# A change to a kernel

A Trainium2 kernel in Tile. Each change is traced through the code before it is run; then its result is given, and at the end why.

## The inputs

From the reference program:

~~~python
D_MODEL = 1024
BATCH = 1
SEQ = 512
DEPTH = 2
N_HEADS_A = 4
HEAD_DIM_A = 128
WIDTH_A = N_HEADS_A * HEAD_DIM_A
CONV_A = 4
CHUNK = 64
SSM_WIDTH = 512
SSM_GROUP = 16
N_GROUPS = SSM_WIDTH // SSM_GROUP
SSM_STATE = 64
D_IN_AB = 4 * WIDTH_A + 2 * N_HEADS_A + SSM_WIDTH
D_MIX_AB = WIDTH_A + SSM_WIDTH
POOL_WINDOWS = (2, 4, 8, 16)
POOL_GROUP = D_MODEL // len(POOL_WINDOWS)
MEM_LEN = 256
N_HEADS_X = 4
HEAD_DIM_X = D_MODEL // N_HEADS_X
D_FF = 2816
CONV_FFN = 3
RMS_EPS = 1e-6
N_EVEN = (DEPTH + 1) // 2
N_ODD = DEPTH // 2
kernel_name = "hybrid_deltanet_s5_pool_decoder"
~~~

The reference program's inputs, by name, type and shape:

~~~text
x: float32 [1, 512, 1024]
mem: float32 [1, 256, 1024]
norm_mix_g: float32 [2, 1024]
norm_xa_g: float32 [2, 1024]
norm_ffn_g: float32 [2, 1024]
norm_mem_g: float32 [1024]
norm_final_g: float32 [1024]
w_in_ab: float32 [1, 1024, 2568]
conv_qkv_a: float32 [1, 4, 1536]
a_log_a: float32 [1, 4]
dt_bias_a: float32 [1, 4]
onorm_g_a: float32 [1, 128]
ssm_lambda_re: float32 [1, 32, 64]
ssm_lambda_im: float32 [1, 32, 64]
ssm_b_re: float32 [1, 32, 64, 16]
ssm_b_im: float32 [1, 32, 64, 16]
ssm_c_re: float32 [1, 32, 16, 64]
ssm_c_im: float32 [1, 32, 16, 64]
ssm_d: float32 [1, 32, 16]
ssm_log_dt: float32 [1, 32]
w_glu_b: float32 [1, 512, 512]
b_glu_b: float32 [1, 512]
w_out_ab: float32 [1, 1024, 1024]
pool_w: float32 [1, 4, 256, 256]
pool_scale: float32 [1, 1024]
xa_wq: float32 [2, 1024, 1024]
xa_wkv: float32 [2, 1024, 2048]
xa_wo: float32 [2, 1024, 1024]
ffn_w_up: float32 [2, 1024, 5632]
ffn_conv: float32 [2, 3, 5632]
ffn_w_down: float32 [2, 2816, 1024]
~~~

## The kernel

This version passes the check below. Parts that the changes do not touch are left out, as marked.

~~~python
import math
from contextlib import ExitStack
import numpy as np
import concourse.bass as bass
import concourse.bacc as bacc
import concourse.tile as tile
from concourse import mybir
from concourse.bass_utils import run_bass_kernel_spmd
from concourse.masks import make_identity
F32 = mybir.dt.float32
F32R = mybir.dt.float32r
I32 = mybir.dt.int32
# ... lines 13 to 18 left out
MEM = 256
# ... lines 20 to 23 left out
EPS = 1e-6
# ... lines 25 to 32 left out
    SMALL[_n] = (_c, _w)
    _c += _w
NSMALL = _c
class Net:
    def __init__(self, tc, A, ctx):
        self.tc, self.nc, self.A = tc, tc.nc, A
        nc = self.nc
# ... lines 40 to 46 stand in the diff
        self.rp = P("rp", 2)
# ... lines 48 to 53 stand in the diff
        nc.scalar.dma_start(self.small, A["small"])
        self.ident = self.cp.tile([128, 128], F32, name="ident")
        make_identity(nc, self.ident)
        self.ones = self.cp.tile([128, 128], F32, name="ones")
        nc.gpsimd.memset(self.ones, 1.0)
    def sm(self, name, i=0, n=1):
        o, w = SMALL[name]
        return self.small[:, o + i : o + i + n]
    def nm(self, s):
        self.n += 1
        return f"{s}_{self.n}"
# ... lines 65 to 71 stand in the diff
    def _prep(self, i):
        nc = self.nc
        src = self.units[i]
        n = src.shape[1]
        raw = self.wp.tile([128, n], F32, tag="raw", bufs=3, name=self.nm("raw"))
        nc.sync.dma_start(raw, src)
        H = self.wp.tile([128, n], F32R, tag="wh", bufs=4, name=self.nm("wh"))
        L = self.wp.tile([128, n], F32R, tag="wl", bufs=4, name=self.nm("wl"))
        nc.scalar.copy(H, raw)
        nc.vector.tensor_tensor(L, raw, H.bitcast(F32), ALU.subtract)
# ... lines 82 to 91 left out
        (wh, wl), (xh, xl) = w, x
        mm(ps, wh, xh, start=start, stop=False)
        mm(ps, wh, xl, start=False, stop=False)
        mm(ps, wl, xh, start=False, stop=stop)
    def split_from(self, src, s="hl", shape=(128, T)):
        H = self.t(F32R, s + "h", shape)
        L = self.t(F32R, s + "l", shape)
        self.nc.scalar.copy(H, src)
        self.nc.vector.tensor_tensor(L, src, H.bitcast(F32), ALU.subtract)
        return H, L
    def rsqrt(self, v, n, s="rs"):
        nc = self.nc
        y = self.tiny(n, s)
        t = self.tiny(n, s + "t")
        hv = self.tiny(n, s + "v")
        nc.vector.tensor_scalar(y.bitcast(I32), v.bitcast(I32), 1, None, ALU.logical_shift_right)
        nc.vector.tensor_scalar(y.bitcast(I32), y.bitcast(I32), -1.0, float(0x5F3759DF), ALU.mult, ALU.add)
        nc.vector.tensor_scalar_mul(hv, v, -0.5)
        for _ in range(3):
            nc.vector.tensor_mul(t, y, y)
            nc.vector.tensor_mul(t, t, hv)
            nc.vector.scalar_tensor_tensor(y, t, 1.5, y, ALU.add, ALU.mult)
        return y
    def norm_begin(self, gname, gi, n=T):
        return dict(g=gname, gi=gi, n=n, hl=[], acc=None, cnt=0, last=None)
    def norm_tile(self, N, x, split=True, hl=None):
# ... lines 118 to 121 left out
        if split:
            g = self.sm(N["g"], N["gi"] * KT + k)
            H, L = hl or (self.t(F32R, "xh", (128, n)), self.t(F32R, "xl", (128, n)))
            nc.scalar.activation(H, x, AF.Copy, scale=g)
            nc.vector.scalar_tensor_tensor(L, x, g, H.bitcast(F32), ALU.mult, ALU.subtract)
            N["hl"].append((H, L))
# ... lines 128 to 137 left out
    def norm_end(self, N, eps=EPS, div=D):
        nc = self.nc
        nt = N["n"] // 128
        ps = self.psum("ss")
        for c in range(nt):
            nc.tensor.matmul(ps[:, c : c + 1], N["acc"][:, c * 128 : (c + 1) * 128], self.ones[:, 0:1], start=True, stop=True)
        v = self.tiny(nt, "ms")
        nc.vector.tensor_scalar(v, ps[:, :nt], 1.0 / div, eps, ALU.mult, ALU.add)
        N["r"] = self.rsqrt(v, nt)
        return N["r"]
    def row(self, r, cols, s="rB", sb=True):
        nc = self.nc
        ps = self.psum("row")
        for j, c in enumerate(cols):
            nc.tensor.matmul(ps[:, j * 128 : (j + 1) * 128], r[:, c : c + 1].to_broadcast([128, 128]), self.ident, start=True, stop=True)
# ... lines 153 to 156 left out
        nc.scalar.copy(B, ps[:, :n])
        return B
    def sel_const(self):
        self.sel = self.cp.tile([128, 32], F32R, name="sel")
        self.nc.vector.memset(self.sel.bitcast(F32), 0.0)
        for i in range(3):
            p = slice(32 * i, 32 * i + 32)
            self.nc.scalar.copy(self.sel[p, :], self.ident[p, p])
    def rows3(self, r, n):
        nc = self.nc
        v = nc.vector
        R = self.rp.tile([128, 128], F32, tag="R3", name=self.nm("R3"))
        v.memset(R, 0.0)
        t = self.tiny(n, "r3")
        part = lambda i: R[:, 32 * i : 32 * i + n]
        v.tensor_copy(part(0).bitcast(F32R), r)
        v.tensor_tensor(t, r, part(0), ALU.subtract)
        v.tensor_copy(part(1).bitcast(F32R), t)
        v.tensor_tensor(part(2).bitcast(F32R), t, part(1), ALU.subtract)
        ps = self.psum("R3")
        nc.tensor.transpose(ps[:, :128], R, self.ident)
        RT = self.rp.tile([128, 128], F32R, tag="RT", name=self.nm("RT"))
        nc.scalar.copy(RT, ps[:, :128])
        return RT
    def rowr(self, RT, cols):
        ps = self.psum("row")
        for j, c in enumerate(cols):
            self.nc.tensor.matmul(ps[:, j * 128 : (j + 1) * 128], self.sel[:, c : c + 1].to_broadcast([128, 128]), RT, start=True, stop=True)
        return ps
    def kv(self, out):
        nc = self.nc
        N = self.norm_begin("g_mem", 0, MEM)
        for q in range(2):
            H4, L4 = (self.zp.tile([128, 4, MEM], F32R, tag="z", name=self.nm("mz")) for _ in range(2))
# ... lines 191 to 197 left out
        r = rB = None
        for m in range(KT):
            w = self.w()
            ps = self.psum("kp")
            for k in range(KT):
                sl = slice(k * 128, (k + 1) * 128)
                self.mm3(ps[:, :MEM], (w[0][:, sl], w[1][:, sl]), N["hl"][k], k == 0, k == KT - 1)
                if k == 3 or (k == 7 and m != 1):
                    yield
# ... lines 207 to 211 left out
            if m == 1:
                rB = self.row(r, (0, 1))
# ... lines 214 to 216 left out
            for mm, pp in todo:
                if mm % 2 == 0:
                    tmp, H2, L2 = (self.t(d, q, (128, 2, MEM)) for d, q in ((F32, "kt"), (F32R, "kh"), (F32R, "kl")))
                e = mm % 2
                nc.vector.tensor_tensor(tmp[:, e, :], pp[:, :MEM], rB, ALU.mult)
                nc.scalar.copy(H2[:, e, :], tmp[:, e, :])
                nc.vector.tensor_tensor(L2[:, e, :], tmp[:, e, :], H2[:, e, :].bitcast(F32), ALU.subtract)
                ks.append((H2[:, e, :], L2[:, e, :]))
            if m == 1:
                yield
        for nb in range(2):
            pss = [self.psum("vp") for _ in range(2)]
            for q in range(4):
                w = self.w()
                for kk in range(2):
# ... lines 232 to 237 left out
                    if k < 7:
                        yield
            for mt in range(2):
                H = self.t(F32R, "vh")
                L = self.t(F32R, "vl")
                nc.scalar.activation(H, pss[mt], AF.Copy, scale=r[:, mt : mt + 1])
                nc.vector.scalar_tensor_tensor(L, pss[mt], r[:, mt : mt + 1], H.bitcast(F32), ALU.mult, ALU.subtract)
                vs.append((H, L))
            yield
    def attention(self, x, N, kv, after):
        nc = self.nc
        ks, vs = kv
        r16 = self.tp.tile([128, 4], F32, tag="r16", bufs=2, name=self.nm("r16"))
        os_ = []
        qs, ptok = {}, {}
        def Q(h):
            qs[h] = []
            for d in range(2):
                qs[h].append(self.split_from(self.proj_ps(N), "q"))
# ... lines 257 to 259 left out
        def S(h):
            ptok[h] = []
            ssum = self.tiny(4, "sum")
            for tp in range(2):
                ps = self.psum("sc", (128, 2, 256))
                for i in range(2):
                    c = 2 * tp + i
# ... lines 267 to 270 left out
                mx = self.tiny(2, "mx")
                nc.vector.reduce_max(mx, ps, AX.X)
                nb = self.tiny(2, "nb")
# ... lines 274 to 281 left out
            for c in range(4):
                pp = ptok[h][c // 2][:, c % 2, :]
# ... lines 284 to 316 left out
    def proj_residual(self, x, hl, after, lead, stages):
# ... lines 318 to 320 left out
        def part(m, a, b):
            if m not in pss:
                pss[m] = (self.w(), self.psum("op"))
# ... lines 324 to 332 left out
        for b in stages:
            for m in range(lead):
                part(m, a, b)
                if b < n:
                    yield
            a = b
        for m in range(lead, KT):
            part(m, 0, n)
            yield
    def ffn(self, l, x, N, after):
        nc = self.nc
        rB = None
        hid = []
        def up(j, half):
            return self.proj_ps(N)
        def taps(j, half, ps):
            h = self.t(F32, "h")
            nc.vector.tensor_tensor(h, ps, rB, ALU.mult)
# ... lines 351 to 353 left out
            nc.scalar.activation(a, h, AF.Copy, scale=cw(2))
            nc.vector.scalar_tensor_tensor(a[:, 1:], h[:, : T - 1], cw(1), a[:, 1:], ALU.mult, ALU.add)
            nc.vector.scalar_tensor_tensor(a[:, 2:], h[:, : T - 2], cw(0), a[:, 2:], ALU.mult, ALU.add)
            if half == 0:
                nc.scalar.activation(a, a, AF.Silu)
            return a
        def join(g, v):
            nc.vector.tensor_tensor(g, g, v, ALU.mult)
            hid.append(self.split_from(g, "f"))
        for gi, (j0, j1) in enumerate(GROUPS):
            hid.clear()
            for j in range(j0, j1):
                p0 = up(j, 0)
                if rB is None:
                    r = self.norm_end(N)
                    p1 = up(j, 1)
                    rB = self.row(r, range(4))
# ... lines 371 to 379 left out
    def pool_mixer(self, x, N, bg):
        nc = self.nc
        ws = [self.w(), self.w()]
        def mm(m):
            gi, e = m // 2, m % 2
            w = ws[gi // 2]
            ps = self.psum("pl")
# ... lines 387 to 392 left out
        self.run(bg, 3)
        rB = self.row(r, range(4))
        order = (0, 1, 6, 7, 4, 5, 2, 3)
        for m in order:
# ... lines 397 to 401 left out
            nc.vector.tensor_tensor(z, pss[m], rB, ALU.mult)
            cur, sh = z, 1
            while sh < win:
# ... lines 405 to 407 left out
                nc.scalar.copy(s[:, :sh], cur[:, :sh])
# ... lines 409 to 411 left out
            nc.vector.scalar_tensor_tensor(d, cur, 1.0 / win, z, ALU.mult, ALU.subtract)
            nc.vector.scalar_tensor_tensor(x[m], d, self.sm("pool_scale", m), x[m], ALU.mult, ALU.add)
            self.run(bg, 2)
    def run(self, bg, n=None):
        while n is None or n > 0:
            if next(bg, bg) is bg:
                return
            if n is not None:
                n -= 1
# ... lines 421 to 427 left out
    def final(self, x, N, out):
        nc = self.nc
        rB = self.row(self.norm_end(N), range(4))
        for m in range(KT):
            o = self.t(F32, "fo")
            nc.vector.scalar_tensor_tensor(o, x[m], self.sm("g_final", m), rB, ALU.mult, ALU.mult)
            nc.sync.dma_start(out[m], o)
    def exp_tiny(self, x, n, em1=False):
        nc = self.nc
        v = nc.vector
        xc, k, r, p = (self.tiny(n, s) for s in ("ex", "ek", "er", "ep"))
        v.tensor_scalar(xc, x, -87.0, 87.0, ALU.max, ALU.min)
        v.tensor_scalar(k, xc, 1.4426950408889634, 12582912.0, ALU.mult, ALU.add)
        v.tensor_scalar(k, k, 12582912.0, None, ALU.subtract)
        v.scalar_tensor_tensor(r, k, -0.693359375, xc, ALU.mult, ALU.add)
        v.scalar_tensor_tensor(r, k, 2.12194440e-4, r, ALU.mult, ALU.add)
        v.tensor_scalar_mul(p, r, 1.0 / 5040)
        for c in (720.0, 120.0, 24.0, 6.0, 2.0, 1.0):
            v.scalar_tensor_tensor(p, p, 1.0 / c, r, ALU.add, ALU.mult)
        v.tensor_scalar(xc.bitcast(I32), k, 127.0, 8388608.0, ALU.add, ALU.mult)
        o = self.tiny(n, "eo")
        if em1:
            v.tensor_mul(o, p, xc)
            v.scalar_tensor_tensor(o, xc, -1.0, o, ALU.add, ALU.add)
        else:
            v.scalar_tensor_tensor(o, p, 1.0, xc, ALU.add, ALU.mult)
        return o
    def log1p_tiny(self, e, n):
        v = self.nc.vector
        s, z, p = (self.tiny(n, q) for q in ("ls", "lz", "lp"))
# ... lines 458 to 477 left out
    def proj_ps(self, N):
        w = self.w()
        ps = self.psum("in")
        for k in range(KT):
            sl = slice(k * 128, (k + 1) * 128)
            self.mm3(ps, (w[0][:, sl], w[1][:, sl]), N["hl"][k], k == 0, k == KT - 1)
        return ps
    def scaled(self, ps, rB, s):
        h = self.t(F32, s)
        self.nc.vector.tensor_tensor(h, ps, rB, ALU.mult)
        return h
    def proj_in(self, N, rB, s):
        return self.scaled(self.proj_ps(N), rB, s), rB
    def conv_silu(self, h, ci):
        nc = self.nc
        a = self.t(F32, "cv")
        cw = lambda i: self.sm("conv", ci * 4 + i)
        nc.scalar.activation(a, h, AF.Copy, scale=cw(3))
        for sh in (1, 2, 3):
            nc.vector.scalar_tensor_tensor(a[:, sh:], h[:, : T - sh], cw(3 - sh), a[:, sh:], ALU.mult, ALU.add)
        nc.scalar.activation(a, a, AF.Silu)
        return a
    def sumsq(self, tiles, s):
        nc = self.nc
        ps = self.psum(s)
        for h, x in enumerate(tiles):
            sq = self.t(F32, "sq")
            nc.scalar.activation(sq, x, AF.Square)
            for c in range(4):
                nc.tensor.matmul(ps[:, h * 4 + c : h * 4 + c + 1], sq[:, c * 128 : (c + 1) * 128], self.ones[:, 0:1], start=True, stop=True)
        return ps
    def mixer0(self, N, kv_out):
        nc = self.nc
        v = nc.vector
        CS = [slice(c * 128, (c + 1) * 128) for c in range(4)]
        b3 = lambda t: t.rearrange("p (c s) -> p c s", c=4)
        wba = self.mp.tile([128, KT, 8], F32, name="wba")
        nc.scalar.dma_start(wba, self.A["wba"].rearrange("p (k c) -> p k c", c=8))
        wb = self.zp.tile([128, KT, 128], F32R, tag="z", name="wb")
# ... lines 517 to 522 stand in the diff
        rB = self.row(r, range(4))
        kT = [self.conv_silu(self.scaled(kps[h], rB, "k"), 4 + h) for h in range(2)]
        psb = self.psum("ba")
        for k in range(KT):
            for i in range(2):
# ... lines 528 to 535 stand in the diff
        bt = self.tiny(32, "bt").rearrange("p (c j) -> p c j", c=4)
        v.tensor_copy(bt, psb[:, :, 32:40])
        v.tensor_tensor(bt, bt, psb[:, :, 0:8], ALU.add)
        ba = self.mp.tile([128, 32], F32, name="ba")
        v.tensor_tensor(ba.rearrange("p (j c) -> p c j", c=4), bt, r.rearrange("p (c o) -> p c o", o=1).to_broadcast([128, 4, 8]), ALU.mult)
        z = self.tiny(16, "z")
        for h in range(4):
            v.tensor_scalar(z[:, h * 4 : h * 4 + 4], ba[:, 16 + h * 4 : 20 + h * 4], self.sm("dt_bias", h), None, ALU.add)
        ein = self.tiny(36, "ein")
        v.tensor_scalar_mul(ein[:, 0:16], ba[:, 0:16], -1.0)
        na = self.tiny(16, "na")
        v.tensor_scalar_mul(na, z, -1.0)
        v.tensor_tensor(ein[:, 16:32], z, na, ALU.min)
        v.tensor_copy(ein[:, 32:36], self.sm("a_log", 0, 4))
        eo = self.exp_tiny(ein, 36)
        beta = self.mp.tile([128, 16], F32, name="beta")
        v.tensor_scalar(beta, eo[:, 0:16], 1.0, None, ALU.add)
        v.reciprocal(beta, beta)
        lp = self.log1p_tiny(eo[:, 16:32], 16)
# ... lines 555 to 566 stand in the diff
        G3 = self.mp.tile([128, 48], F32, name="G3")
        v.tensor_copy(G3[:, 0:16], psg[:, 0:16])
# ... lines 569 to 591 stand in the diff
            d = self.t(F32, "dec")
            for c in range(4):
# ... lines 594 to 600 stand in the diff
            for c in range(4):
                nc.tensor.transpose(ps[:, CS[c]], vT[h][:, CS[c]], self.ident)
            x1 = self.t(F32, "bv")
            for c in range(4):
                hc = 4 * h + c
                nc.scalar.activation(x1[:, CS[c]], ps[:, CS[c]], AF.Copy, scale=beta[:, hc : hc + 1])
# ... lines 607 to 627 stand in the diff
            Kb.append(kb)
            v.tensor_tensor(kb, kh, ps, ALU.mult)
        def amat(h):
            ps = self.psum("At")
            for c in range(4):
                nc.tensor.matmul(ps[:, CS[c]], KhT[h][:, CS[c]], Kb[h][:, CS[c]], start=True, stop=True)
            a = self.t(F32, "At")
            v.tensor_tensor(a, ps, decT[h], ALU.mult)
            At.append(a)
            for b in range(4):
                o = Zin[32 * b : 32 * b + 32, :, 4 * h : 4 * h + 4]
                i = b3(a)[32 * b : 32 * b + 32, :, 32 * b : 32 * b + 32]
                nc.scalar.copy(o.rearrange("p t c -> p c t"), i)
# ... lines 641 to 746 stand in the diff
                E = self.t(F32, "E")
                nc.gpsimd.tensor_tensor(b3(E), b3(At[h]), self.mk[:, lev : lev + 1, :].to_broadcast([128, 4, 128]), ALU.mult)
                ps = self.psum("Y")
                for c in range(4):
                    nc.tensor.matmul(ps[:, CS[c]], E[:, CS[c]], Xl[h][:, CS[c]], start=True, stop=True)
                Y = self.t(F32, "Y")
                nc.scalar.copy(Y, ps)
                Ys.append(Y)
            return Ys
        def Xstage(lev, Ys):
            for h in range(4):
                p2 = self.psum("Xu")
                for c in range(4):
                    nc.tensor.matmul(p2[:, CS[c]], Ys[h][:, CS[c]], Xu[h][:, CS[c]], start=True, stop=True)
                if lev == 0:
                    p1 = self.psum("Xl")
                    for c in range(4):
# ... lines 764 to 778 stand in the diff
            for c in range(4):
                nc.tensor.matmul(ps[:, CS[c]], Xu[h][:, CS[c]], bV[h][:, CS[c]], start=True, stop=True)
            a = self.t(F32, "U")
            nc.scalar.copy(a, ps)
            U.append(a)
            ps = self.psum("W")
            for c in range(4):
                nc.tensor.matmul(ps[:, CS[c]], Kbg[h][:, CS[c]], Xu[h][:, CS[c]], start=True, stop=True)
# ... lines 787 to 794 stand in the diff
            if c:
                self.run(bg, 1)
                pw = self.psum("wS")
                for h in range(4):
                    nc.tensor.matmul(pw[:, CS[h]], WT[h][:, CS[c]], S[:, CS[h]], start=True, stop=True)
                vn = self.t(F32, "vn")
                for h in range(4):
                    v.tensor_tensor(vn[:, CS[h]], U[h][:, CS[c]], pw[:, CS[h]], ALU.subtract)
                vns = [vn[:, CS[h]] for h in range(4)]
            else:
                vns = [U[h][:, CS[0]] for h in range(4)]
            self.run(bg, 1)
            if c < 3:
                pS = self.psum("S")
                for h in range(4):
                    nc.tensor.matmul(pS[:, CS[h]], Kbar[h][:, CS[c]], vns[h], start=True, stop=True)
# ... lines 811 to 813 left out
                else:
                    for h in range(4):
                        hc = 4 * h + c
                        v.scalar_tensor_tensor(Sn[:, CS[h]], S[:, CS[h]], eGL[:, hc : hc + 1], pS[:, CS[h]], ALU.mult, ALU.add)
            po = self.psum("o")
            for h in range(4):
                if c:
                    nc.tensor.matmul(po[:, CS[h]], S[:, CS[h]], qg[h][:, CS[c]], start=True, stop=False)
                nc.tensor.matmul(po[:, CS[h]], vns[h], QK[h][:, CS[c]], start=c == 0, stop=True)
# ... lines 823 to 831 stand in the diff
        m2 = self.tiny(16, "m2")
        v.tensor_mul(m2, c_, c_)
        v.tensor_tensor(m2, m2, pso[:, :16], ALU.mult)
# ... lines 835 to 841 stand in the diff
            ps = self.rowr(Ro, range(4 * h, 4 * h + 4))
            a = self.t(F32, "ya")
            v.scalar_tensor_tensor(a, oT[h], self.sm("onorm"), gs[h], ALU.mult, ALU.mult)
# ... lines 845 to 859 stand in the diff
        y = lambda s, n=16: self.tiny(n, s)
        j4 = lambda t: t.rearrange("p (j k) -> p j k", k=4)
        one = lambda t, k: j4(t)[:, :, k : k + 1].rearrange("p j o -> p (j o)")
        kv = self.cp.tile([128, 4], F32, name="kvec")
        for k in range(4):
            nc.gpsimd.memset(kv[:, k : k + 1], float(k + 1))
        kb = kv.rearrange("p (o k) -> p o k", o=1).to_broadcast([128, 16, 4])
        jb = lambda t: t.rearrange("p (j o) -> p j o", o=1).to_broadcast([128, 16, 4])
        dt = self.exp_tiny(self.sm("log_dt", 0, 16), 16)
# ... lines 869 to 872 left out
        em1 = self.exp_tiny(X4, 64, em1=True)
# ... lines 874 to 876 left out
        v.tensor_scalar(k, k, 12582912.0, None, ALU.subtract)
# ... lines 878 to 896 left out
        self.lp = lp = self.mp.tile([128, 3, 16, 5], F32, name="lp")
# ... lines 898 to 902 left out
        self.m4 = self.mp.tile([128, 16], F32, name="m4")
        v.tensor_scalar(self.m4, one(em1, 3), 1.0, None, ALU.add)
        rot = self.mp.tile([128, 2, 16], F32, name="rot")
# ... lines 906 to 932 left out
        self.bs = self.mp.tile([128, 2, 16, 4], F32, name="bs")
# ... lines 934 to 937 left out
        r16 = self.mp.tile([128, 2, 16], F32, name="r16s")
        q15 = lambda i: self.rQ[:, i, :, 15:16].rearrange("p j o -> p (j o)")
        g = nc.gpsimd
        ta, tb = (self.mp.tile([128, 16], F32, name=q) for q in ("r16a", "r16b"))
        g.tensor_tensor(ta, q15(0), rot[:, 0, :], ALU.mult)
        g.tensor_tensor(tb, q15(1), rot[:, 1, :], ALU.mult)
        g.tensor_tensor(r16[:, 0, :], ta, tb, ALU.subtract)
        g.tensor_tensor(ta, q15(0), rot[:, 1, :], ALU.mult)
# ... lines 946 to 951 stand in the diff
        tmp = self.mp.tile([128, 2, 16, n // 2], F32, name=s + "t")
        g.memset(T_[:, 0, :, 0:1], 1.0)
        g.memset(T_[:, 1, :, 0:1], 0.0)
        g.tensor_copy(T_[:, :, :, 1:2], r.rearrange("p q (j o) -> p q j o", o=1))
        m = 2
        while m < n:
            for o, cnt, base, mul in ((m, 1, m // 2, m // 2), (m + 1, m - 1, 1, m)):
                sh = [128, 16, cnt]
                A_, B_ = (T_[:, q, :, mul : mul + 1].to_broadcast(sh) for q in range(2))
                c_, s_ = (T_[:, q, :, base : base + cnt] for q in range(2))
                co, so = (T_[:, q, :, o : o + cnt] for q in range(2))
                t0, t1 = (tmp[:, q, :, :cnt] for q in range(2))
# ... lines 964 to 967 left out
                g.tensor_tensor(co, co, t0, ALU.subtract)
# ... lines 969 to 971 left out
    def ssm_weights(self, ut):
# ... lines 973 to 978 left out
        Bc = lambda q: bcz[:, q, :].rearrange("p (j o c) -> p j o c", j=4, o=1).to_broadcast(S4)
        Sc = lambda t: t.rearrange("p j (l o) -> p j l o", o=1).to_broadcast(S4)
        v4 = lambda t: t.rearrange("p (j l c) -> p j l c", j=4, l=4)
        def combo(out, a, sa, b, sb, sub):
            t = self.t(F32, "sw")
            g.tensor_tensor(out, a, sa, ALU.mult)
            g.tensor_tensor(v4(t), b, sb, ALU.mult)
            g.tensor_tensor(out, out, v4(t), ALU.subtract if sub else ALU.add)
        br, bi = Sc(self.bs[:, 0, js, :]), Sc(self.bs[:, 1, js, :])
# ... lines 988 to 995 stand in the diff
        g.tensor_tensor(v4(t), Bc(3), l_r, ALU.mult)
        g.tensor_tensor(cim[:, :, 1:5, :], Bc(2), l_n, ALU.mult)
        g.tensor_tensor(cim[:, :, 1:5, :], cim[:, :, 1:5, :], v4(t), ALU.subtract)
        z3 = lambda q: bcz[:, q, :].rearrange("p (j o c) -> p j o c", j=4, o=1)
        nc.scalar.copy(cre[:, :, 0:1, :], z3(2))
        nc.scalar.activation(cim[:, :, 0:1, :], z3(3), AF.Copy, scale=-1.0)
        ct = self.t(F32, "ct", (128, 4, 8, 16))
        st = self.t(F32, "st", (128, 4, 8, 16))
        S8 = [128, 4, 8, 16]
        Pa = lambda q: self.rP[:, q, js, :].rearrange("p j (a o) -> p j a o", o=1).to_broadcast(S8)
        Qb = lambda q: self.rQ[:, q, js, :].rearrange("p j (o b) -> p j o b", o=1).to_broadcast(S8)
# ... lines 1007 to 1009 left out
        g.tensor_tensor(ct, ct, tt, ALU.subtract)
# ... lines 1011 to 1016 left out
        for src in (wr, wi):
            o = self.t(F32, "rep")
            nc.scalar.copy(v4(o), v4(src)[:, :, 3:4, :].to_broadcast(S4))
            rep.append(o)
        return dict(wr=wr, wi=wi, rep=rep, cre=cre, cim=cim, ct=ct, st=st)
    def ssm_stationary(self, W):
        nc = self.nc
        g = nc.gpsimd
        wr, wi, rep, cre, cim = (W[k] for k in ("wr", "wi", "rep", "cre", "cim"))
        w1 = []
        for src in (wr, wi):
            ps = self.psum("w1")
            for j in range(4):
                nc.tensor.transpose(ps[:, j * 128 : j * 128 + 128], src[:, j * 128 : j * 128 + 128], self.ident)
            o = self.t(F32, "w1")
            nc.scalar.copy(o, ps)
            w1.append(o)
        ps = self.psum("w3")
        for j in range(4):
            for q, (b, c) in enumerate(((rep[0], cre), (rep[1], cim))):
                nc.tensor.matmul(ps[:, j * 128 : j * 128 + 128], b[:, j * 128 : j * 128 + 128], c[:, j, 0:4, :], start=q == 0, stop=q == 1)
        w3 = self.t(F32, "w3", (128, 4, 128))
        g.memset(w3, 0.0)
        p3 = ps.rearrange("p (j c) -> p j c", j=4)
        for tau in range(4):
            r = slice(tau * 32, tau * 32 + 32)
            nc.scalar.copy(w3[r, :, tau * 32 :], p3[r, :, : 128 - tau * 32])
        W.update(w1=w1, w3=w3)
    def ssm_u(self, N, ut, rBp):
        nc = self.nc
        ps = self.proj_ps(N)
        U = self.t(F32, "su", (128, 4, 128))
        p4 = ps.rearrange("p (n q) -> p q n", q=4)
        for j in range(4):
            for tau in range(4):
                nc.scalar.copy(U[tau * 32 : tau * 32 + 32, j, :], p4[j * 32 : j * 32 + 32, tau, :])
        nc.vector.tensor_tensor(U, U, rBp.rearrange("p (o n) -> p o n", o=1).to_broadcast([128, 4, 128]), ALU.mult)
        return U
    def ssm_scan(self, ut, U, W):
        nc = self.nc
        v, g = nc.vector, nc.gpsimd
        ct, st = W["ct"], W["st"]
        f = lambda t: t.rearrange("p j n -> p (j n)")
        pv = []
        for q in range(2):
            ps = self.psum("V", (128, 4, 128))
            for j in range(4):
                nc.tensor.matmul(ps[:, j, :], W["w1"][q][:, j * 128 : j * 128 + 128], U[:, j, :], start=True, stop=True)
            pv.append(ps)
        S3 = (128, 4, 128)
        zr, zi, t0, t1 = (self.t(F32, "sz", S3) for _ in range(4))
        v.tensor_tensor(zr, pv[0], ct, ALU.mult)
        v.tensor_tensor(t0, pv[1], st, ALU.mult)
        v.tensor_tensor(zi, pv[1], ct, ALU.mult)
        v.tensor_tensor(t1, pv[0], st, ALU.mult)
        g.tensor_tensor(zr, zr, t0, ALU.add)
        g.tensor_tensor(zi, zi, t1, ALU.subtract)
        for j in range(4):
            m4 = self.m4[:, ut * 4 + j : ut * 4 + j + 1].to_broadcast([128, 128])
            v.tensor_tensor_scan(t0[:, j, :], m4, zr[:, j, :], 0.0, ALU.mult, ALU.add)
            v.tensor_tensor_scan(t1[:, j, :], m4, zi[:, j, :], 0.0, ALU.mult, ALU.add)
        xr, xi = zr, zi
        xr, xi = self.t(F32, "sx", S3), self.t(F32, "sx", S3)
        a, b = self.t(F32, "sa", S3), self.t(F32, "sb", S3)
        L = lambda t: t[:, :, 0:127]
        R = lambda t: t[:, :, 1:128]
        g.memset(xr[:, :, 0:1], 0.0)
        g.memset(xi[:, :, 0:1], 0.0)
        v.tensor_tensor(R(xr), L(t0), L(ct), ALU.mult)
        g.tensor_tensor(R(a), L(t1), L(st), ALU.mult)
        v.tensor_tensor(R(xi), L(t1), L(ct), ALU.mult)
        g.tensor_tensor(R(b), L(t0), L(st), ALU.mult)
        v.tensor_tensor(R(xr), R(xr), R(a), ALU.subtract)
        v.tensor_tensor(R(xi), R(xi), R(b), ALU.add)
        W.update(xr=xr, xi=xi)
    def ssm_out(self, ut, U, W):
        nc = self.nc
        v = nc.vector
        S3 = (128, 4, 128)
        xr, xi = W["xr"], W["xi"]
        py = self.psum("sy", S3)
        for j in range(4):
            nc.tensor.matmul(py[:, j, :], W["cre"][:, j, 1:5, :], xr[:, j, :], start=True, stop=False)
            nc.tensor.matmul(py[:, j, :], W["cim"][:, j, 1:5, :], xi[:, j, :], start=False, stop=False)
            nc.tensor.matmul(py[:, j, :], W["w3"][:, j, :], U[:, j, :], start=False, stop=True)
        Y = self.t(F32, "sY", S3)
        for j in range(4):
            d = self.sm("ssm_d", ut * 4 + j)
            v.scalar_tensor_tensor(Y[:, j, :], U[:, j, :], d, py[:, j, :], ALU.mult, ALU.add)
        o = self.t(F32, "sg")
        o4 = o.rearrange("p (n q) -> p q n", q=4)
        for j in range(4):
            for tau in range(4):
                nc.scalar.activation(o4[j * 32 : j * 32 + 32, tau, :], Y[tau * 32 : tau * 32 + 32, j, :], AF.Gelu_apprx_tanh)
        return o
    def glu(self, ys):
        nc = self.nc
        hl = [self.split_from(y, "gl") for y in ys]
        out = []
        for m in range(4):
            if m % 2 == 0:
                w = self.w()
            ps = self.psum("glu")
# ... lines 1120 to 1124 left out
            nc.vector.tensor_tensor(s, s, ys[m], ALU.mult)
            out.append(s)
        return out
def trunk(tc, A, out, ctx):
# ... lines 1129 to 1131 left out
    U = n.units
# ... lines 1133 to 1143 left out
    def load_x(N=None):
        x = []
        for k in range(KT):
            t = n.t(F32, "x")
            nc.sync.dma_start(t, A["xT"][k])
            x.append(t)
# ... lines 1150 to 1152 left out
    n.mp = ctx.enter_context(tc.tile_pool(name="mp", bufs=1))
# ... lines 1154 to 1156 left out
    with tc.tile_pool(name="mix", bufs=1) as n.pp:
        N = n.norm_begin("g_mix", 0)
# ... lines 1159 to 1161 left out
        kv = []
        ya, ys = n.mixer0(N, kv)
        yb = n.glu(ys)
        hl = [n.split_from(y, "mx") for y in ya + yb]
        x = load_x()
        N = n.norm_begin("g_xa", 0)
        for _ in n.proj_residual(x, hl, lambda m: n.norm_tile(N, x[m]), 3, (4, 6, 7, 8)):
            pass
    if True:
        for l in range(2):
            if l == 1:
                N = n.norm_begin("g_xa", 1)
                kv = []
                bg = n.kv(kv)
                n.pool_mixer(x, Nn, bg)
                n.run(bg)
# ... lines 1178 to 1180 left out
            n.attention(x, N, kv, lambda m: n.norm_tile(Nf, x[m]))
# ... lines 1182 to 1199 left out
    for nme, src in (("g_mix", "norm_mix_g"), ("g_xa", "norm_xa_g"), ("g_ffn", "norm_ffn_g"), ("g_mem", "norm_mem_g"), ("g_final", "norm_final_g")):
# ... lines 1201 to 1249 left out
~~~

## The check

Each version is built for the chip and then run in the instruction-level simulator with its race detector on. The run must end, and the outputs must be finite and agree with the reference within bounds. A version can fail by a data race, a semaphore race, a deadlock, NaN or inf, wrong values, a read of memory that it has not written, or a refusal by the build. The simulator fills memory that was never written with NaN and refuses most reads of bytes that still belong to an earlier tile. Tile gives a tile its slot at its first write; tiles of one tag take their slots in the order in which the code first writes them, while other ready work may be reordered; a deadlock over slots is found when the kernel is built.

## Change 1, to the kernel above

~~~diff
--- before.py
+++ after.py
@@ -40,7 +40,7 @@
         P = lambda name, bufs, **k: ctx.enter_context(tc.tile_pool(name=name, bufs=bufs, **k))
         self.cp = P("cp", 1)
         self.wp = P("wp", 1)
-        self.ap_ = P("ap", 60)
+        self.ap_ = P("ap", 57)
         self.sc = None
         self.tp = P("tp", 8)
         self.zp = P("zp", 4)
@@ -48,6 +48,7 @@
         self.ps = P("ps", 8, space=bass.MemoryType.PSUM)
         self.n = 0
         self.units = []
+        self.tset = "n"
         self.prepped = {}
         self.ui = 0
         self.small = self.cp.tile([128, NSMALL], F32, name="small")
@@ -65,7 +66,7 @@
     def t(self, dt=F32, s="t", shape=(128, T)):
         return self.ap_.tile(list(shape), dt, tag="a", name=self.nm(s))
     def tiny(self, n, s="y", dt=F32):
-        return self.tp.tile([128, n], dt, tag=f"n{n}", name=self.nm(s))
+        return self.tp.tile([128, n], dt, tag=f"{self.tset}{n}", name=self.nm(s))
     def psum(self, s="ps", shape=(128, 512)):
         return self.ps.tile(list(shape), F32, tag="ps", name=self.nm(s))
     LOOK = 2
@@ -517,6 +518,7 @@
         nc.gpsimd.memset(wb.bitcast(F32), 0.0)
         nc.scalar.copy(wb[:, :, 0:8], wba)
         v.tensor_tensor(wb[:, :, 32:40], wba, wb[:, :, 0:8].bitcast(F32), ALU.subtract)
+        bg = self.kv(kv_out)
         kps = [self.proj_ps(N)]
         r = self.norm_end(N)
         kps.append(self.proj_ps(N))
@@ -528,8 +530,7 @@
                 nc.tensor.matmul(psb, wb[:, k, :], N["hl"][k][i], start=k + i == 0, stop=k == KT - 1 and i == 1)
         bf = self.t(F32, "bf")
         nc.scalar.copy(bf, psb)
-        for h in (2, 3):
-            kT.append(self.conv_silu(self.scaled(self.proj_ps(N), rB, "k"), 4 + h))
+        kT.append(self.conv_silu(self.scaled(self.proj_ps(N), rB, "k"), 6))
         psb = self.psum("bt", (128, 4, 128))
         for c in range(4):
             nc.tensor.transpose(psb[:, c, :], bf[:, CS[c]], self.ident)
@@ -555,12 +556,20 @@
         g = self.tiny(16, "g")
         v.scalar_tensor_tensor(g, z, 0.0, lp, ALU.max, ALU.add)
         v.scalar_tensor_tensor(g.rearrange("p (h c) -> p h c", c=4), g.rearrange("p (h c) -> p h c", c=4), -1.0, eo[:, 32:36].rearrange("p (h o) -> p h o", o=1).to_broadcast([128, 4, 4]), ALU.mult, ALU.mult)
-        self.ssm_params()
+        kT.append(self.conv_silu(self.scaled(self.proj_ps(N), rB, "k"), 7))
         rBp = self.mp.tile([128, 128], F32, name="rBp")
         for tau in range(4):
             p = slice(tau * 32, tau * 32 + 32)
             nc.scalar.copy(rBp[p, :], rB.rearrange("p (n q) -> p q n", q=4)[p, tau, :])
-        us = [self.ssm_u(N, 0, rBp), self.ssm_u(N, 1, rBp)]
+        self.ssm_params()
+        us = [self.ssm_u(N, 0, rBp)]
+        ps = self.sumsq(kT, "ssk")
+        va = self.tiny(16, "ssk")
+        v.tensor_scalar(va, ps[:, :16], EPS, None, ALU.add)
+        rkG = self.mp.tile([128, 32], F32, name="rkG")
+        rk = rkG[:, 0:16]
+        v.tensor_copy(rk, self.rsqrt(va, 16))
+        us.append(self.ssm_u(N, 1, rBp))
         psg = self.psum("G")
         nc.tensor.matmul(psg[:, 0:16], self.triu, g, start=True, stop=True)
         nc.tensor.matmul(psg[:, 16:32], self.ones, g, start=True, stop=True)
@@ -569,23 +578,17 @@
         v.tensor_copy(G3[:, 32:48], psg[:, 16:32])
         v.tensor_tensor(G3[:, 16:32], G3[:, 32:48], G3[:, 0:16], ALU.subtract)
         G = G3[:, 0:16]
-        e3 = self.exp_tiny(G3, 48)
-        eG3 = self.mp.tile([128, 48], F32, name="eG3")
-        v.tensor_copy(eG3, e3)
-        eG, eGL = eG3[:, 0:16], eG3[:, 32:48]
-        ps = self.sumsq(kT, "ssk")
-        va = self.tiny(16, "ssk")
-        v.tensor_scalar(va, ps[:, :16], EPS, None, ALU.add)
-        rkG = self.mp.tile([128, 32], F32, name="rkG")
-        rk = rkG[:, 0:16]
-        v.tensor_copy(rk, self.rsqrt(va, 16))
-        v.tensor_copy(rkG[:, 16:32], eG)
-        us.append(self.ssm_u(N, 2, rBp))
         Gb = self.mp.tile([128, 32], F32, name="Gb")
         v.tensor_copy(Gb[:, 0:16], G)
         v.tensor_copy(Gb[:, 16:32], beta)
+        us.append(self.ssm_u(N, 2, rBp))
         RG = self.rows3(Gb, 32)
+        eG3 = self.mp.tile([128, 48], F32, name="eG3")
+        v.tensor_copy(eG3, self.exp_tiny(G3, 48))
+        eG, eGL = eG3[:, 0:16], eG3[:, 32:48]
+        v.tensor_copy(rkG[:, 16:32], eG)
         us.append(self.ssm_u(N, 3, rBp))
+        Rk = self.rows3(rkG, 32)
         decT = []
         for h in range(4):
             ps = self.rowr(RG, range(4 * h, 4 * h + 4))
@@ -594,7 +597,6 @@
                 v.tensor_scalar(d[:, CS[c]], ps[:, CS[c]], G[:, 4 * h + c : 4 * h + c + 1], 0.0, ALU.subtract, ALU.min)
             nc.scalar.activation(d, d, AF.Exp)
             decT.append(d)
-        sw = {0: self.ssm_weights(0)}
         bV, vT = [], []
         def vtr(h):
             ps = self.psum("vt")
@@ -607,21 +609,18 @@
             bV.append(x1)
         def vproj(h):
             vT.append(self.conv_silu(self.scaled(self.proj_ps(N), rB, "v"), 8 + h))
-        vproj(0)
-        Rk = self.rows3(rkG, 32)
         sK = self.mp.tile([128, 16], F32, name="sK")
         sKb = self.mp.tile([128, 16], F32, name="sKb")
-        v.tensor_mul(sKb, rk, eG3[:, 16:32])
-        v.tensor_mul(sK, rk, beta)
-        v.tensor_mul(sK, sK, eG)
+        v.tensor_copy(sKb, eG3[:, 16:32])
+        v.tensor_mul(sK, beta, eG)
         KhT, At, Kbg, Kbar = [], [], [], []
         Zin = self.zp.tile([128, 32, 32], F32, tag="z", name=self.nm("Zin"))
         nc.gpsimd.memset(Zin, 0.0)
         Kb = []
         def khat(h):
             ps = self.rowr(Rk, range(4 * h, 4 * h + 4))
-            kh = self.t(F32, "kh")
-            v.tensor_tensor(kh, kT[h], ps, ALU.mult)
+            kh = kT[h]
+            v.tensor_tensor(kh, kh, ps, ALU.mult)
             KhT.append(kh)
             ps = self.rowr(RG, range(16 + 4 * h, 20 + 4 * h))
             kb = self.t(F32, "kb")
@@ -641,106 +640,119 @@
         def ktok(h):
             ps = self.psum("kt")
             for c in range(4):
-                nc.tensor.transpose(ps[:, CS[c]], kT[h][:, CS[c]], self.ident)
+                nc.tensor.transpose(ps[:, CS[c]], KhT[h][:, CS[c]], self.ident)
             x1 = self.t(F32, "kbg")
             x2 = self.t(F32, "kbar")
             for c in range(4):
                 hc = 4 * h + c
-                v.tensor_scalar_mul(x1[:, CS[c]], ps[:, CS[c]], sK[:, hc : hc + 1])
+                nc.scalar.activation(x1[:, CS[c]], ps[:, CS[c]], AF.Copy, scale=sK[:, hc : hc + 1])
                 nc.scalar.activation(x2[:, CS[c]], ps[:, CS[c]], AF.Copy, scale=sKb[:, hc : hc + 1])
             Kbg.append(x1)
             Kbar.append(x2)
+        def invert():
+            Zt = self.zp.tile([128, 32, 32], F32, tag="z", name=self.nm("Zt"))
+            v.transpose(Zt.rearrange("p t s -> p (t s)"), Zin.rearrange("p t m -> p (t m)"))
+            X = self.zp.tile([128, 32, 32], F32, tag="z", name=self.nm("X"))
+            nc.gpsimd.memset(X, 0.0)
+            nc.gpsimd.memset(X.rearrange("p t s -> p (t s)")[:, ::33], 1.0)
+            tmp = self.zp.tile([128, 1024], F32, tag="z", name=self.nm("Xt"))
+            for s in range(31):
+                n, q = 31 - s, s + 1
+                tv = tmp[:, : n * q].rearrange("p (a b) -> p a b", b=q)
+                v.tensor_tensor(tv, Zt[:, s + 1 :, s : s + 1].to_broadcast([128, n, q]), X[:, s : s + 1, 0:q].to_broadcast([128, n, q]), ALU.mult)
+                v.tensor_tensor(X[:, s + 1 :, 0:q], X[:, s + 1 :, 0:q], tv, ALU.subtract)
+                yield
+            yield
+            XT = tmp.rearrange("p (s t) -> p s t", s=32)
+            nc.scalar.copy(XT.rearrange("p s t -> p t s"), X)
+            v.transpose(Zin.rearrange("p t m -> p (t m)"), X.rearrange("p t s -> p (t s)"))
+            v.transpose(Zt.rearrange("p s m -> p (s m)"), XT.rearrange("p s t -> p (s t)"))
+            D_ = (Zin, Zt)
+            for h in range(4):
+                for lst, src, e in ((Xl, D_[1], 0), (Xu, D_[0], 1)):
+                    xx = self.t(F32, "X")
+                    nc.gpsimd.memset(xx, 0.0)
+                    for b in range(4):
+                        o = b3(xx)[32 * b : 32 * b + 32, :, 32 * b : 32 * b + 32]
+                        i = src[32 * b : 32 * b + 32, :, 4 * h : 4 * h + 4].rearrange("p j c -> p c j")
+                        if e:
+                            nc.scalar.copy(o, i)
+                        else:
+                            v.tensor_copy(o, i)
+                    lst.append(xx)
+        Xl, Xu = [], []
+        qT, QK, qg, gs = [], [], [], []
+        ssq = self.mp.tile([128, 16], F32, name="ssq")
+        def qproj(h):
+            qT.append(self.conv_silu(self.scaled(self.proj_ps(N), rB, "q"), h))
+        def qk(h):
+            ps = self.psum("qk")
+            for c in range(4):
+                nc.tensor.matmul(ps[:, CS[c]], KhT[h][:, CS[c]], qT[h][:, CS[c]], start=True, stop=True)
+            a = decT[h]
+            v.tensor_tensor(a, ps, a, ALU.mult)
+            QK.append(a)
+            psq = self.sumsq(qT[h : h + 1], "ssq")
+            v.tensor_scalar(ssq[:, 4 * h : 4 * h + 4], psq[:, :4], EPS, None, ALU.add)
+            ps = self.rowr(Rk, range(16 + 4 * h, 20 + 4 * h))
+            a = qT[h]
+            v.tensor_tensor(a, a, ps, ALU.mult)
+            qg.append(a)
+        def gproj(h):
+            a = self.scaled(self.proj_ps(N), rB, "gt")
+            nc.scalar.activation(a, a, AF.Silu)
+            gs.append(a)
+        sw, ys = {}, []
+        inv = invert()
+        vproj(0)
         khat(0)
         khat(1)
+        sw[0] = self.ssm_weights(0)
         vproj(1)
+        amat(0)
+        amat(1)
         khat(2)
         khat(3)
-        amat(0)
-        amat(1)
         vproj(2)
         amat(2)
         amat(3)
         for d in decT:
             nc.gpsimd.tensor_tensor(b3(d), b3(d), self.triu.rearrange("p (o s) -> p o s", o=1).to_broadcast([128, 4, 128]), ALU.mult)
+        self.run(inv, 4)
+        vproj(3)
         ktok(0)
         ktok(1)
-        Zt = self.zp.tile([128, 32, 32], F32, tag="z", name=self.nm("Zt"))
-        v.transpose(Zt.rearrange("p t s -> p (t s)"), Zin.rearrange("p t m -> p (t m)"))
-        X = self.zp.tile([128, 32, 32], F32, tag="z", name=self.nm("X"))
-        nc.gpsimd.memset(X, 0.0)
-        nc.gpsimd.memset(X.rearrange("p t s -> p (t s)")[:, ::33], 1.0)
-        tmp = self.zp.tile([128, 1024], F32, tag="z", name=self.nm("Xt"))
-        for s in range(31):
-            n, q = 31 - s, s + 1
-            tv = tmp[:, : n * q].rearrange("p (a b) -> p a b", b=q)
-            v.tensor_tensor(tv, Zt[:, s + 1 :, s : s + 1].to_broadcast([128, n, q]), X[:, s : s + 1, 0:q].to_broadcast([128, n, q]), ALU.mult)
-            v.tensor_tensor(X[:, s + 1 :, 0:q], X[:, s + 1 :, 0:q], tv, ALU.subtract)
-        XT = tmp.rearrange("p (s t) -> p s t", s=32)
-        nc.scalar.copy(XT.rearrange("p s t -> p t s"), X)
-        Du = Zin
-        v.transpose(Du.rearrange("p t m -> p (t m)"), X.rearrange("p t s -> p (t s)"))
-        Dl = Zt
-        v.transpose(Dl.rearrange("p s m -> p (s m)"), XT.rearrange("p s t -> p (s t)"))
-        vproj(3)
+        self.run(inv, 5)
+        qproj(0)
         ktok(2)
         ktok(3)
+        sw[1] = self.ssm_weights(1)
+        self.run(inv, 5)
+        qproj(1)
+        self.ssm_stationary(sw[0])
         vtr(0)
         vtr(1)
-        qT = []
-        def qproj(h):
-            qT.append(self.conv_silu(self.scaled(self.proj_ps(N), rB, "q"), h))
-        QK, qg = [], []
-        def qk(h):
-            ps = self.psum("qk")
-            for c in range(4):
-                nc.tensor.matmul(ps[:, CS[c]], KhT[h][:, CS[c]], qT[h][:, CS[c]], start=True, stop=True)
-            a = self.t(F32, "qk")
-            v.tensor_tensor(a, ps, decT[h], ALU.mult)
-            QK.append(a)
-            ps = self.rowr(Rk, range(16 + 4 * h, 20 + 4 * h))
-            a = self.t(F32, "qg")
-            v.tensor_tensor(a, qT[h], ps, ALU.mult)
-            qg.append(a)
-        qproj(0)
+        self.run(inv, 5)
+        qproj(2)
         vtr(2)
         vtr(3)
-        qproj(1)
-        self.ssm_stationary(sw[0])
-        qproj(2)
+        self.run(inv, 5)
+        qproj(3)
         qk(0)
         self.ssm_scan(0, us[0], sw[0])
-        sw[1] = self.ssm_weights(1)
-        qproj(3)
+        self.run(inv, 5)
+        gproj(0)
         qk(1)
-        gs = []
-        def gproj(h):
-            a = self.scaled(self.proj_ps(N), rB, "gt")
-            nc.scalar.activation(a, a, AF.Silu)
-            gs.append(a)
-        gproj(0)
+        self.ssm_stationary(sw[1])
+        sw[2] = self.ssm_weights(2)
+        self.run(inv, 3)
+        gproj(1)
         qk(2)
         qk(3)
-        ys = [self.ssm_out(0, us[0], sw[0])]
-        psq = self.sumsq(qT, "ssq")
-        ssq = self.mp.tile([128, 16], F32, name="ssq")
-        v.tensor_scalar(ssq, psq[:, :16], EPS, None, ALU.add)
-        gproj(1)
-        self.ssm_stationary(sw[1])
+        ys.append(self.ssm_out(0, us[0], sw[0]))
         gproj(2)
         gproj(3)
-        Xl, Xu = [], []
-        for h in range(4):
-            for lst, src, e in ((Xl, Dl, 0), (Xu, Du, 1)):
-                xx = self.t(F32, "X")
-                nc.gpsimd.memset(xx, 0.0)
-                for b in range(4):
-                    o = b3(xx)[32 * b : 32 * b + 32, :, 32 * b : 32 * b + 32]
-                    i = src[32 * b : 32 * b + 32, :, 4 * h : 4 * h + 4].rearrange("p j c -> p c j")
-                    if e:
-                        nc.scalar.copy(o, i)
-                    else:
-                        v.tensor_copy(o, i)
-                lst.append(xx)
+        self.run(inv)
         def Ystage(lev):
             Ys = []
             for h in range(4):
@@ -764,15 +776,14 @@
                         nc.tensor.matmul(p1[:, CS[c]], Xu[h][:, CS[c]], Ys[h][:, CS[c]], start=True, stop=True)
                     v.tensor_tensor(Xl[h], Xl[h], p1, ALU.subtract)
                 v.tensor_tensor(Xu[h], Xu[h], p2, ALU.subtract)
-        bg = self.kv(kv_out)
         Ys = Ystage(0)
         self.ssm_scan(1, us[1], sw[1])
         Xstage(0, Ys)
-        self.run(bg, 2)
+        self.run(bg, 1)
         Ys = Ystage(1)
-        self.run(bg, 2)
+        self.run(bg, 1)
         Xstage(1, Ys)
-        self.run(bg, 2)
+        self.run(bg, 1)
         U, WT = [], []
         for h in range(4):
             ps = self.psum("U")
@@ -787,8 +798,9 @@
             a = self.t(F32, "W")
             nc.scalar.copy(a, ps)
             WT.append(a)
-        sw[2] = self.ssm_weights(2)
         ys.append(self.ssm_out(1, us[1], sw[1]))
+        self.ssm_stationary(sw[2])
+        sw[3] = self.ssm_weights(3)
         oT = [self.t(F32, "oT") for _ in range(4)]
         S = None
         for c in range(4):
@@ -823,9 +835,7 @@
             for h in range(4):
                 nc.scalar.copy(oT[h][:, CS[c]], po[:, CS[h]])
             S = Sn if c < 3 else S
-        self.ssm_stationary(sw[2])
         self.ssm_scan(2, us[2], sw[2])
-        sw[3] = self.ssm_weights(3)
         pso = self.sumsq(oT, "sso")
         c_ = self.rsqrt(ssq, 16)
         v.tensor_scalar_mul(c_, c_, 128.0 ** -0.5)
@@ -835,7 +845,9 @@
         v.tensor_scalar(m2, m2, 1.0 / 128, EPS, ALU.mult, ALU.add)
         ro = self.rsqrt(m2, 16)
         v.tensor_mul(ro, ro, c_)
-        self.run(bg, 6)
+        self.run(bg, 3)
+        self.ssm_stationary(sw[3])
+        self.run(bg, 3)
         Ro = self.rows3(ro, 16)
         ya = []
         for h in range(4):
@@ -845,15 +857,13 @@
             v.tensor_tensor(a, a, ps, ALU.mult)
             ya.append(a)
         ys.append(self.ssm_out(2, us[2], sw[2]))
-        self.run(bg, 6)
-        self.ssm_stationary(sw[3])
+        self.ssm_scan(3, us[3], sw[3])
         self.run(bg, 4)
-        self.ssm_scan(3, us[3], sw[3])
-        self.run(bg, 6)
         ys.append(self.ssm_out(3, us[3], sw[3]))
         self.run(bg)
         return ya, ys
     def ssm_params(self):
+        self.tset = "q"
         nc = self.nc
         v = nc.vector
         lr, li = self.sm("lam_re", 0, 16), self.sm("lam_im", 0, 16)
@@ -946,6 +956,7 @@
         g.tensor_tensor(tb, q15(1), rot[:, 0, :], ALU.mult)
         g.tensor_tensor(r16[:, 1, :], ta, tb, ALU.add)
         self.rP = self.rot_powers(r16, 8, "rP")
+        self.tset = "n"
     def rot_powers(self, r, n, s):
         g = self.nc.gpsimd
         T_ = self.mp.tile([128, 2, 16, n], F32, name=s)
@@ -988,8 +999,8 @@
         wr, wi = self.t(F32, "wbr"), self.t(F32, "wbi")
         combo(v4(wr), Bc(0), br, Bc(1), bi, True)
         combo(v4(wi), Bc(0), bi, Bc(1), br, False)
-        cre = self.pp.tile([128, 4, 5, 32], F32, tag="cre", bufs=1, name=self.nm("cre"))
-        cim = self.pp.tile([128, 4, 5, 32], F32, tag="cim", bufs=1, name=self.nm("cim"))
+        cre = self.pp.tile([128, 4, 5, 32], F32, tag="cre", bufs=2, name=self.nm("cre"))
+        cim = self.pp.tile([128, 4, 5, 32], F32, tag="cim", bufs=2, name=self.nm("cim"))
         l_r, l_i, l_n = (Sc(self.lp[:, q, js, 1:5]) for q in range(3))
         combo(cre[:, :, 1:5, :], Bc(2), l_r, Bc(3), l_i, True)
         t = self.t(F32, "swn")
~~~

### Trace

1. Hunks in order.
- `ap` pool 60 to 57 slots, tag "a", 128x512 fp32, 2 KiB per partition each.
- `tset` added; `tiny` tags become `q{n}` inside `ssm_params`, new tag sets in `tp` (8 bufs).
- `bg = self.kv(kv_out)` created earlier; it is a generator, so nothing is traced until `run`.
- `kT[2]`, `kT[3]` projections spread out; `ssm_params`, `sumsq(kT)`, `rk`, `eG3`, `Rk` moved.
- `sw[0]` moved later.
- `sK`, `sKb` lose the factor `rk`; `khat` scales `kT[h]` in place; `ktok` transposes `KhT[h]`, and `x1` moves to ScalarE.
- Inversion becomes generator `invert`, tag "z" of `zp` (4 slots).
- `qk` writes into `decT[h]` and `qT[h]` in place, with `sumsq` per head into `ssq`.
- Call order changed; `sw[1]`, `sw[2]`, `sw[3]` and the stationaries come earlier; `run(bg, n)` counts smaller.
- `cre`, `cim` bufs 1 to 2 in `pp`.

2. Algebra of `ktok`. Before: transpose of `kT` times `rk*beta*eG` and `rk*eG3[16:32]`. After: `KhT = kT * row(rk)`, transposed, carries `rk` per token; `sK = beta*eG`, `sKb = eG3[:, 16:32]`. The products agree. `sumsq(kT, "ssk")` is traced before `khat` overwrites `kT`, and all four `kT` exist by then. `activation(..., AF.Copy, scale=pointer)` from PSUM to SBUF is a ScalarE form with fp32 operands, legal for that engine.

3. First reads of moved names. `rkG[:, 0:16]` is written after `us[0]`, `rkG[:, 16:32]` after `eG3`, and `Rk = self.rows3(rkG, 32)` follows both. `RG` and `Rk` use tags "R3" and "RT" with 2 slots: both `RT` stay live until the last `rowr` (`qk(3)`), and `Ro` takes a slot after that. `g` (tag n16) is held across `ssm_params`, which now draws from q tags; between its write and `psg` come `va` and three `rsqrt` tiles, five live at most out of 8. `ssm_params` precedes `sw[0]`.

4. `qk` in place. `a = decT[h]` is multiplied after `amat(h)` and after the `triu` masking, both traced earlier. `psq = self.sumsq(qT[h : h + 1])` writes columns 0..3 (local h = 0) and is read as `psq[:, :4]`, before `qT[h]` is scaled. The four calls fill `ssq` columns 0..15 before `rsqrt(ssq, 16)`. Values match the old version.

5. Generator count. `invert` yields 31 times in the loop and once after: 32. The calls are 4+5+5+5+5+5+3 = 32. `self.run(inv)` then traces `XT`, the transposes and `Xl`, `Xu`, before `Ystage(0)`. The first `run(inv, 4)` follows `amat(3)`, so `Zin` is complete when `v.transpose(Zt...)` reads it.

6. Tag "z", 4 slots: `wb` is last read in the `psb` matmuls, then `Zin`, `Zt`, `X`, `tmp` take four. The `mz` tiles of `kv` are first written at the first `run(bg, 1)`, after `invert` ends. No cycle appears here.

7. Weight stream. `w()` consumes `units` in list order. Projection order stays k0..k3, u0..u3, v0..v3, q0..q3, g0..g3, then `kv`, since no `run(bg)` precedes `gproj(3)`. The `kv` units follow in the same order however the yields are cut, and `self.run(bg)` drains the rest before `glu`.

8. Tags "cre", "cim", 2 slots. The last reader of `cre[i]` is `ssm_out(i)`. Write order: `sw[0]`, `sw[1]`, then `sw[2] = self.ssm_weights(2)` before `run(inv, 3)`. That is the third tile, traced before `ys.append(self.ssm_out(0, ...))`. So `cre[2]` waits for `ssm_out(0)`. Is that a cycle? `ssm_out(0)` needs `py` (tag "ps"), `Y` and `o` (tag "a"). `cre[0]` is released after the matmuls into `py`, which read `cre[0]`, `cim[0]`, `xr`, `xi`, `w3`, `us[0]`, all written before `sw[2]`. Only `py` is needed, and "ps" tiles are first written in code order. Between `sw[2]` and `py` stand the "ps" tiles of `gproj(1)`, `qk(2)`, `qk(3)`: 1+3+3 = 7, with `py` the eighth. The printed part of `ssm_weights` uses no PSUM.

9. Eight banks and eight tiles: `py` gets a bank once all tiles traced before `gproj(1)` are released, even if the seven are held. Those earlier ones (`qk(1)`, `ssm_stationary(sw[1])`) are evacuated into "a" tiles or `ssq`, written before `sw[2]`, so they do not depend on `cre[2]`. The order of "a" writes matters only to the later tiles: in `combo`, the first instruction `g.tensor_tensor(out, a, sa)` blocks on `cre[2]`, while `g.tensor_tensor(v4(t), b, sb)` is independent and can be reordered ahead. The "swn" tile, `ct`, `st` and `rep` are likewise first written without `cre[2]`. In any case `py` is reachable by count: bank eight exists. The weights for `gproj(1)` need `raw`, `wh`, `wl` slots, the last two released by earlier matmuls. The matmuls of `qk(2)` read `KhT`, `qT`; `sumsq` needs an `sq` tile of tag "a" before its first PSUM write, so `py` does depend on "a" slots being available after those of `sw[2]`.

10. Count of "a" live at `sw[2]`. `N["hl"]`: 16 (allocation lines 1159 to 1161 are left out; `hl` may come from elsewhere). `rB` 1, `KhT` 2 (heads 2, 3), `decT`/`QK` 4, `At` 4, `Kbg` 4, `Kbar` 4, `bV` 4, `qT`/`qg` 4, `us` 4, `gs` 1: 32, or 48 with `hl`. SSM: `sw[0]` holds `w3`, `xr`, `xi` (3); `sw[1]` holds `w1` 2, `w3`, `ct`, `st` (5): 56. `sw[2]` keeps `wr`, `wi`, `rep` 2, `ct`, `st` (6) until `ssm_stationary(sw[2])`, far later: 62. The `t` of `combo`, "swn" and `bcz` stay held until `cre[2]`, `cim[2]` get slots: 65, plus `gs[1]` and `sq`.

11. The 62 must be tested against the passing code. At old `ssm_out(0)`, leaving out the `sw[1]` tiles held until `cre[1]` and `cim[1]` get slots: `rB`, `At`, `Kbg`, `Kbar`, `bV`, `QK`, `qg`, `us` give 29, `qT` 4 (until `sumsq`), `gs` 1, `sw[0]` 3, `sw[1]` 6: 43, with `hl` 59, plus `Y`, `o`, 61 at first sight. `xr`, `xi`, `w3` free after the matmuls, so by this count it fits 60 with `hl` in "a". The old count therefore allows either placement. `norm_tile` defaults to `self.t`, but takes an `hl` argument, and the `mix` pool `pp` opens just before this norm; the calling lines are left out.

12. Both cases. With `hl` in "a", 62 exceeds 57: `sw[2]` tiles wait for slots held until `gproj(3)` or `ssm_out`, whose own "a" tiles come later in write order, a cycle found at build. With `hl` outside, the peak is near 50 and fits; later peaks (`Xl`, `Xu` 8, `gs` 4, `kv` tiles) also need checking: `At`, `Kbg`, `Kbar`, `bV`, `QK`, `qg`, `gs` 28, `us` 3, `ys` 1, `X` 8, `Ys` 4, `sw[1]` 5, `sw[2]` 9, total 58 at `ssm_scan(1)` if all `Ys` are live. `t`s and `bcz` freed after `ssm_out(0)` correct this to 55, but the scan needs four `sz` plus `sx`, `sa`, `sb` before `Xstage(0)` frees `Ys`. `w1` frees after `pv`, not before `zr` is needed: 55+4 = 59; `pv` matmuls need no "a" slot, so `w1` frees first: 53+4 = 57. Then `xr` needs a slot: `zr`, `zi` free after the scans, giving two for `xr`, `xi`. `a`, `b` need two more, and `t0`, `t1`, `st` stay held until they are written. `Xstage(0)` allocates no "a" tile and frees `Ys` and needs only banks, so this closes. Next, `Ystage(1)`, `U`, `WT` replace `At`, `bV`, `Kbg` as they go, while the first `run(bg, 1)` uses `mz`.

13. Space: 6 KiB freed in `ap`; `cre`, `cim` add 2x2560 bytes; q tags add 8 slots each of at least n16 and n64 (8x64 + 8x256 = 2560 bytes); dropped n-tag sizes may offset it. The total cannot be formed.

14. Weighing. No value or unwritten-read fault was found. The printed default of `norm_tile` puts `hl` in tag "a", giving 62 or more live tiles against 57 at `sw[2]`, compounded by the third `cre` waiting on `ssm_out(0)`. A slot deadlock at build is the forecast; a space refusal ranks second.

Verdict before the run: it deadlocks (chance of passing: 30 in 100).

### Result

The version deadlocked.

~~~text
DeadlockException: Deadlock detected!
Tile wh_357_2030 (needed by I-2032, InstTensorCopy from kernel.py::81) is waiting for a slot of tag 'wh' of pool 'wp' (bufs=4); all of that tag's slots are held by wh_281_1618, wh_291_1687, wh_311_1796, wh_341_1921.
Tile bv_289_1670 (needed by I-1671, InstActivation from kernel.py::608) is waiting for a slot of tag 'a' of pool 'ap' (bufs=57); all of that tag's slots are held by At_203_1200, At_205_1211, At_219_1287, At_221_1298, bv_277_1591, bv_279_1601, bv_287_1660, ct_190_1142, ct_258_1494, cv_242_1434, cv_269_1551, cv_285_1649, cv_57_324, cv_65_382, cv_85_484, dec_161_1007, dec_163_1018, dec_165_1029, dec_167_1040, kbar_233_1367, kbar_236_1382, kbar_245_1446, kbar_248_1461, kbg_232_1366, kbg_235_1381, kbg_244_1445, kbg_247_1460, rB_53_312, rep_262_1504, rep_263_1506, st_191_1143, st_259_1495, su_121_73 [cut]
If the tiles on a line above must be live at the same time, raise bufs= for their tag or give some of them another tag.
  line 1256, in kernel: with tile.TileContext(nc, schedule_with_timeline_sim=True) as tc, ExitStack() as ctx:
~~~

## Trying a fix

`bv_289`, the output of `vtr(3)`, finds no slot of tag "a"; `wh_357` merely queues behind it. The printed holders, cut at `su_121`, recount to 57: At 4, `bv` 3, `KhT` 3, `qT` 3, `decT` 4, `kbg` and `kbar` 8, `rB` 1, `us` 4, `sw[0]` 5, `sw[1]` 6, and likely 16 of `N["hl"]`. `sw[1] = self.ssm_weights(1)`, moved before `qproj(1)`, sets it off: its `wbr`, `wbi`, `rep`, `ct`, `st` wait for `ssm_stationary(sw[1])` or later, and those need "a" tiles written after `bv_289`. `sw[2]` before `ssm_out(0)` repeats the slip. A repair must lower the live count; more slots would spend the space given to `cre`, `cim`. Both sets move to where the count has fallen.

~~~diff
--- before.py
+++ after.py
@@ -727,5 +727,4 @@
         ktok(2)
         ktok(3)
-        sw[1] = self.ssm_weights(1)
         self.run(inv, 5)
         qproj(1)
@@ -744,6 +743,4 @@
         gproj(0)
         qk(1)
-        self.ssm_stationary(sw[1])
-        sw[2] = self.ssm_weights(2)
         self.run(inv, 3)
         gproj(1)
@@ -751,4 +748,6 @@
         qk(3)
         ys.append(self.ssm_out(0, us[0], sw[0]))
+        sw[1] = self.ssm_weights(1)
+        self.ssm_stationary(sw[1])
         gproj(2)
         gproj(3)
@@ -785,4 +784,5 @@
         Xstage(1, Ys)
         self.run(bg, 1)
+        sw[2] = self.ssm_weights(2)
         U, WT = [], []
         for h in range(4):
~~~

Without `sw[1]`, 54 tiles are live after `qproj(3)`, and `ssm_scan(0)` peaks at exactly 57 once `KhT[0]` and `w1` are free. `sw[1]` then starts from 47, and `sw[2]` from about 35 after `Xstage(1)`, with `cre[0]` already released. The 57 leaves no spare slot, so a left-out tile could break it. The space total and the kv tiles during the chunk loop remain the other risks; the count favours a pass. Chance of passing: 71 in 100.

The patched version passed the check.

The run confirms that the slot deadlock is gone with 57 slots kept; the patched version was not run on a chip. Of the 57 holders the message prints 33 names; the other 24 are inferred from the code. The patch cures the fault and gives up most of the early building: `sw[1]` now comes later than in the kernel before the change, and `sw[2]` only a little earlier, before the `U` and `WT` loop instead of after it. The move of `sw[2]` was never tested alone. "A repair must lower the live count" is stronger than the runs show, since no run tried more slots. That the mixer's `N["hl"]` tiles use tag "a" rests on left-out lines.

## Why change 1 failed

Tiles of one tag are first written in code order, which is Tile's rule. At `vtr(3)` each release left needs a later "a" tile: the `ssq` PSUM tile in `qk(0)` needs `sq` first, so the later "ps" tiles of `ssm_scan` and `gproj` stall and `N["hl"]` stays held.

The kernel before the change was protected by its order: it needed 52 of 60 slots there, because `sw[1]` came after `ssm_scan(0, ...)` and only one `qT` existed.

On a chip. The build stops while the instructions are being ordered, so no program exists and nothing reaches a chip.

The trace in hindsight. The pool was right, the place wrong. Steps 10 and 12 decided it; the 62 of step 10 recounts correctly, but no earlier point was counted. Step 12, "`sw[2]` tiles wait for slots", and step 14, "against 57 at `sw[2]`", miss the first stall, in `vtr(3)`. Steps 10 to 14 rested on left-out lines for `hl`; the holder count reaches 57 only with its 16 tiles in "a". The third `cre` waiting on `ssm_out(0)` is not in the message, and the patched version traces `sw[2]` after that call. The space doubt of step 13 closes: the patched version keeps the same pools. Step 3 overstates one lifetime, without effect on the result: only `Rk` stays live until `qk(3)`, and `RG` is last read in `khat(3)`.

To carry over. When a change shrinks a shared tag's `bufs` or moves calls that allocate or release its tiles, keep a running count of live tiles call by call from the first moved call, or from the start when `bufs` shrinks, not only at the suspected peak. At the first point over the limit, check whether any release is reachable without a later tile of that tag.
